# A change to a kernel

A Trainium2 kernel in raw Bass. Each change is traced through the code before it is run; then its result is given, and at the end why.

## The inputs

From the reference program:

~~~python
D_MODEL = 1024
BATCH = 1
SEQ = 512
DEPTH = 1
N_MEM = 256
EPS = 1e-6
GLA_HEADS = 4
GLA_DK = D_MODEL // (2 * GLA_HEADS)
GLA_DV = D_MODEL // GLA_HEADS
GLA_RANK = 16
GLA_GATE_NORM = 16.0
GLA_CHUNK = 64
DSA_HEADS = 8
DSA_KV_HEADS = 2
DSA_HD = D_MODEL // DSA_HEADS
IDX_HEADS = 8
IDX_DIM = 64
TOPK_MAX = 256
Q_BLOCK = 128
REL_BUCKETS = 32
REL_MAX_DIST = 128
X_HEADS = 4
X_HD = D_MODEL // X_HEADS
N_BRANCH = 3
SPLIT_SIZES = (
    GLA_HEADS * GLA_DK,
    GLA_HEADS * GLA_DK,
    GLA_HEADS * GLA_DV,
    GLA_RANK,
    GLA_HEADS * GLA_DV,
    DSA_HEADS * DSA_HD,
    DSA_KV_HEADS * DSA_HD,
    DSA_KV_HEADS * DSA_HD,
    IDX_HEADS * IDX_DIM,
    IDX_DIM,
    IDX_HEADS,
    DSA_HEADS * DSA_HD,
    X_HEADS * X_HD,
    X_HEADS * X_HD,
    N_BRANCH * D_MODEL,
)
W_IN_COLS = 11352
DEPTH_2 = 2
N_A_LAYERS = DEPTH_2 // 2
N_B_LAYERS = DEPTH_2 - N_A_LAYERS
HEAD_DIM = 64
ROPE_THETA = 10000.0
MLSTM_HEADS = 4
MLSTM_DQK = MLSTM_DV // 2
MLSTM_CHUNK = 64
def setup_inputs(seed=0):
    out = dict(first_inputs(seed))
    for name, value in second_inputs(seed + 1).items():
        if name != "x":
            out[name + "_2"] = value
    return out
def setup_inputs(seed=0):
    import zlib
    import numpy as np
    out = dict(_drawn_inputs(seed))
    spreads = {}
    factors = {'g_mem': 5.444,
     'g_mem_2': 3.64,
     'sinks_b_2': 27.334,
     'b_gla_a': 3.147,
     'g_gla': 2.872,
     'g_mlstm_out_2': 3.06,
     'g_kv_2': 8.0}
    for name, (base, spread) in spreads.items():
        noise = np.random.default_rng([zlib.crc32(name.encode()), seed]).standard_normal(out[name].shape)
        drawn = base * np.exp(spread * noise) if base else spread * noise
        out[name] = __import__('jax').numpy.asarray(drawn.astype(out[name].dtype))
    for name, factor in factors.items():
        out[name] = (out[name] * factor).astype(out[name].dtype)
    return out
~~~

## The kernel

This version passes the check below. Parts that the changes do not touch are left out, as marked.

~~~python
import math
from contextlib import ExitStack
import numpy as np
import concourse.bass as bass
from concourse import mybir
F32 = mybir.dt.float32
F32R = mybir.dt.float32r
I32 = mybir.dt.int32
U32 = mybir.dt.uint32
ALU = mybir.AluOpType
ACT = mybir.ActivationFunctionType
AX = mybir.AxisListType
P = 128
D = 1024
T = 512
NT = T // P
KT = D // P
C = 256
# ... lines 19 to 25 left out
X_H, X_HD = 4, 256
# ... lines 27 to 29 left out
MEM_H, MEM_HD = 4, 64
# ... lines 31 to 54 left out
        for half in range(2):
            order.append(6 * (block // 3) + 3 * half + block % 3)
    return order
SWA_ORDER = swa_columns()
# ... lines 59 to 117 left out
    def next(self, sem, by=1):
        self.at[sem.name] = self.at.get(sem.name, 0) + by
        self.eng.wait_ge(sem, self.at[sem.name])
    def link(self, instruction):
        self.links += 1
        instruction.then_inc(self.chain, 1)
        self.eng.wait_ge(self.chain, self.links)
def build(nc, stream, x_in, mem_in, mem2_in, consts, cols, gposts, wup, gmlb, pos_in, line, out):
    ctx = ExitStack()
    with ctx:
# ... lines 128 to 131 left out
            def place(tensor, at, shape, dt=F32):
                with ExitStack() as inner:
                    if at:
                        inner.enter_context(nc.sbuf_tensor(f"before_{tensor}", [P, int(at * 256)], F32))
                    return inner.enter_context(nc.sbuf_tensor(tensor, shape, dt))
# ... lines 137 to 145 left out
        small = sb("small", [P, 512])
        place, close = region("H", 32)
        hhi = place("hhi", 0, [P, KT, T], F32R)
        hlo = place("hlo", 16, [P, KT, T], F32R)
        o_ffn = place("o_ffn", 0, [P, NT, D])
        xn_ffn = place("xn_ffn", 16, [P, NT, D])
# ... lines 152 to 157 stand in the diff
        mo = place("mo", 28, [P, 2, T])
        close()
        place, close = region("XR", 16)
        X = place("X", 0, [P, NT, D])
# ... lines 162 to 169 left out
        place, close = region("R", 99)
# ... lines 171 to 240 left out
        rb = place("rb", 89, [P, NT, C])
        slg0 = place("slg0", 93, [P, 2, 2, C])
        memxb = place("memxb", 70, [P, 2, D])
        memjb = place("memjb", 62, [P, 2, D])
# ... lines 245 to 250 stand in the diff
        ahi = place("ahi", 0, [P, FFT, T], F32R)
        alo = place("alo", 44, [P, FFT, T], F32R)
# ... lines 253 to 259 stand in the diff
        u64 = K[:, K_U64:K_U64 + P]
        u128 = K[:, K_U128:K_U128 + P]
        ones = K[:, K_ONE:K_ONE + P]
        swa = K[:, K_SWA:K_SWA + C]
# ... lines 264 to 269 left out
        ss = small[:, 0:16]
        root = small[:, 16:32]
        rstd = small[:, 32:48]
        iwt = small[:, 48:80].rearrange("p (t h) -> p t h", t=NT)
        nmax = small[:, 80:88].rearrange("p (b t) -> p b t", b=2)
        psum_ = small[:, 340:348].rearrange("p (b t) -> p b t", b=2)
        prec = small[:, 360:368].rearrange("p (b t) -> p b t", b=2)
        top8 = small[:, 96:104]
        dec = small[:, 104:136].rearrange("p (h c) -> p h c", h=GLA_H)
        lgt = small[:, 136:168].rearrange("p (t g) -> p t g", t=NT)
        lex = small[:, 184:200].rearrange("p (t h) -> p t h", t=NT)
        lgf = small[:, 200:216].rearrange("p (t h) -> p t h", t=NT)
# ... lines 282 to 289 stand in the diff
        posi = small[:, 316:320].bitcast(I32)
        lden = small[:, 320:324]
        def seen(qt):
            return maskt[:, sum(MASK_COLS[:qt - 1]):sum(MASK_COLS[:qt])]
# ... lines 294 to 301 left out
        S = {}
# ... lines 303 to 310 left out
        for name in """x_loaded0 x_loaded1 x_loaded2 x_loaded3 vectors_loaded ident_loaded tables_loaded gate_w_loaded
# ... lines 312 to 316 left out
                score_masked lg_psum lg_ready p_exp p_norm p_turned pt_ready pv_psum o_copied o_sq o_sum o_root
# ... lines 318 to 325 left out
        def _(pe):
# ... lines 327 to 337 left out
            def gemm_features(hi, lo, groups=(0, P), tokens=T, arrival=None, between=None):
# ... lines 339 to 351 left out
            def gemm_tokens(hi, lo, width=C, tiles=NT, arrival=None, between=None):
                nonlocal n, m
                slot_begin()
                p = n % 2
                for t in range(tiles):
                    if between:
                        between(t)
                    out_ = PS[:, 2 * (m % 2) + t // 2, (t % 2) * C:(t % 2) * C + width]
                    for i, k in enumerate(row_order(m) if arrival is normed_twice else range(KT)):
                        if arrival and t == 0:
                            arrival(i)
                        last = three(out_, i, KT, (hi[:, k, t * P:t * P + P], lo[:, k, t * P:t * P + P]),
                                     (whi[:, p, k, 0:width], wlo[:, p, k, 0:width]))
                last.then_inc(slot_used[p], 1)
                n, m = n + 1, m + 1
# ... lines 367 to 407 left out
            def turn_normed(src, ready):
                stored()
                tiles = src.shape[1]
                for t in range(tiles):
                    w.next(ready)
                    for k in row_order(m):
                        last = nc.tensor.transpose(PS[:, k, t * P:t * P + P], src[:, t, k * P:k * P + P], ident)
# ... lines 415 to 423 left out
            def memory_pairs(q_, slot=None):
                def logits(u):
                    b = 0 if u else 4
                    for t in range(NT):
                        for i in range(2):
                            r = slice(MEM_HD * i, MEM_HD * i + MEM_HD)
                            last = nc.tensor.matmul(PS[:, b + 2 * i + t // 2, (t % 2) * C:(t % 2) * C + M],
                                                    q_[r, u, t * P:t * P + P], mk2[r, u, :], start=True, stop=True)
                            if t == NT - 1:
                                last.then_inc(S["lg_psum"], 1)
                def turn(h):
                    b = (0 if h // 2 else 4) + 2 * (h % 2)
                    w.next(S["p_norm"])
                    for j in range(2):
                        for t in range(NT):
                            last = nc.tensor.transpose(PS[:, b + j, t * P:t * P + P], xp2[:, h, t, j * P:j * P + P], ident)
# ... lines 440 to 449 left out
                logits(0)
# ... lines 451 to 453 left out
                logits(1)
                for h in range(3):
                    turn(h)
                values(0)
# ... lines 458 to 463 stand in the diff
                    pe.wait_ge(pair_free[query % 2], query // 2 + 1)
                    if h:
                        w.next(S["p_exp"])
                    for t in range(NT):
                        for i in range(2):
                            last = nc.tensor.matmul(PS[:, 4 + t // 2, (t % 2) * C:(t % 2) * C + M], xq[:, 2 * h + i, t * P:t * P + P],
                                                    mk[:, 2 * h + i, :], start=(i == 0), stop=(i == 1))
                    last.then_inc(S["lg_psum"], 1)
                def turn():
                    w.next(S["p_norm"])
                    if h:
                        w.next(S["o_copied"])
                    for j in range(2):
                        for t in range(NT):
                            last = nc.tensor.transpose(PS[:, 6 + j, t * P:t * P + P], xp[:, h % 2, t, j * P:j * P + P], ident)
# ... lines 479 to 486 left out
                return logits, turn, values
            def index_scores(qt, half):
                for h in range(4 * half, 4 * half + 4):
                    if qt > 1 or half:
# ... lines 491 to 494 left out
            def merge(beside=None, arrival=None, ahead=None):
                for c in range(4):
                    if c == 3 and ahead:
                        ahead()
                    gemm_features(hhi, hlo, between=beside if c == 0 else None)
# ... lines 500 to 504 left out
            gemm_features(hhi, hlo, groups=(0,), arrival=normed)
            gemm_features(hhi, hlo)
            pe.wait_ge(S["tables_loaded"], 16)
            pe.wait_ge(pair_free[0], 1)
            for t in range(NT):
                nc.tensor.transpose(PS[:, 4, t * 32:t * 32 + 32], spT[IDX_D:IDX_D + 32, t * P:t * P + P],
                                    ident[IDX_D:IDX_D + 32, IDX_D:IDX_D + 32])
            nc.tensor.matmul(PS[0:DSA_H, 5, 0:384], relb_v, hot, start=True, stop=True).then_inc(S["iw_turned"], 1)
            gemm_features(hhi, hlo)
# ... lines 514 to 615 left out
            def logits(u):
                pair_, qt = u // NT, u % NT
                if u:
                    w.next(S["lg_ready"])
                if qt == 0:
                    pe.wait_ge(pair_free[query_slot[pair_] % 2], query_slot[pair_] // 2 + 1)
                for i in range(2):
                    last = nc.tensor.matmul(PS[:, 4 + i, 0:(qt + 1) * P], dq[:, 2 * pair_ + i, qt * P:qt * P + P],
                                            dk[:, pair_ // 2, 0:(qt + 1) * P], start=True, stop=True)
                last.then_inc(S["lg_psum"], 1)
# ... lines 626 to 643 left out
            def units(first):
                def at(g, late):
# ... lines 646 to 648 left out
                    else:
                        turn(u)
                        if u + 1 < 4 * NT:
                            logits(u + 1)
                return at
            query_slot, value_slot = [m + 1, m + 3, m + 5, m + 7], m + 2
            gemm_features(hhi, hlo)
            gemm_features(hhi, hlo)
            gemm_tokens(hhi, hlo, between=lambda t: logits(0) if t == 2 else None)
            for c in range(7):
                gemm_features(hhi, hlo, between=units(2 * c))
# ... lines 660 to 662 left out
            def turn_memory():
                w.next(S["o_copied"])
                w.next(S["lg_ready"])
                w.next(S["p_exp"], 4 * NT)
                for t in range(2):
                    w.next(S["memn_ready"])
                    for k in range(KT):
                        last = nc.tensor.transpose(PS[:, 4 + k % 4, k // 4 * C + t * P:k // 4 * C + t * P + P],
                                                   memx[:, t, k * P:k * P + P], ident)
# ... lines 672 to 677 left out
            for c in range(4):
                gemm_tokens(cmhi, cmlo, tiles=2)
            heads = [cross_head(h, m + h) for h in range(X_H)]
            def cross_steps(c):
                def at(g, late):
                    q = 2 * g + late
                    if q == 1 and c < X_H:
# ... lines 685 to 687 left out
                    if q == 2 and c:
                        heads[c - 1][2]()
                return at
            gemm_features(hhi, hlo)
# ... lines 692 to 697 stand in the diff
            merge()
            def pair_split(i):
                if i % 2 == 0:
                    w.next(S["y_lo"])
            project(dhi, dlo, 4, pair_split)
            def feed_forward():
# ... lines 704 to 712 left out
                with pe.Fori(0, FFT // 2) as i:
                    for p, g, kk, mm in ((a, ga, ka, ma), (b, gb, kb, mb)):
                        pe.wait_ge(lo_ready[p], i + (kk + 1))
                        pe.wait_ge(pair_free[g], i + mm)
                        for j in range(2):
                            for at_, k in enumerate(order):
                                if p == a and j == 0 and at_ >= 2:
                                    pe.wait_ge(S["hlo_ready"], h0 + at_ - 1)
                                last = three(PS[:, 2 * g + j, :], at_, KT,
                                             (whi[:, p, k, j * P:j * P + P], wlo[:, p, k, j * P:j * P + P]),
                                             (hhi[:, k, :], hlo[:, k, :]))
# ... lines 724 to 748 left out
            for c in range(4):
# ... lines 750 to 755 left out
                elif c == 2:
                    w.next(S["logf_ready"])
                    nc.tensor.matmul(PS[:, 4, 0:16], u128, small[:, 200:216], start=True, stop=True).then_inc(S["cl_psum"], 1)
# ... lines 759 to 788 left out
            for k in range(6):
                if k >= 4:
                    w.next(S["y_lo"])
                for t in range(NT):
                    if k == 0:
                        w.next(S["hm_done"])
                    last = nc.tensor.transpose(PS[:, 4 + k % 4, t * P:t * P + P],
                                               hm[:, t].rearrange("p h d -> p (h d)")[:, k * P:k * P + P], ident)
# ... lines 797 to 803 left out
            gemm_tokens(hhi, hlo, arrival=normed_twice, between=lambda t: w.next(S["hlo_ready"]) if t == 2 else None)
# ... lines 805 to 808 left out
            def turn_rotated(src):
                b = other_pair()
                w.next(S["rope_done"])
                for j in range(2):
                    for t in range(NT):
                        last = nc.tensor.transpose(PS[:, b + j, t * P:t * P + P], src[:, t, j * P:j * P + P], ident)
                    last.then_inc(S["rope_turned"], 1)
            def turn_memory_half(first):
                b = other_pair()
                for t in range(2):
                    if first == 0:
                        w.next(S["memn_ready"])
                    for i in range(4):
                        last = nc.tensor.transpose(PS[:, b + i % 2, i // 2 * C + t * P:i // 2 * C + t * P + P],
                                                   memxb[:, t, (first + i) * P:(first + i) * P + P], ident)
                        if t:
                            last.then_inc(S["norm_turned"], 1)
            def logits(u):
                pair_, half = u // 2, u % 2
                if u:
                    w.next(S["lg_ready"])
                for t in (2 * half, 2 * half + 1):
                    k0, o0 = max(t - 1, 0) * P, 0 if t else P
                    for i in range(2):
                        r = slice(SW_HD * i, SW_HD * i + SW_HD)
                        last = nc.tensor.matmul(PS[:, 4 + i, (t % 2) * C + o0:(t % 2) * C + C], qrT[r, pair_, t * P:t * P + P],
                                                krT[r, pair_ // 3, k0:t * P + P], start=True, stop=True)
                last.then_inc(S["lg_psum"], 1)
            def turn(u):
                w.next(S["p_norm"])
                if u:
# ... lines 840 to 846 stand in the diff
                if u == 0:
                    pe.wait_ge(pair_free[value_slot % 2], value_slot // 2 + 1)
                for j, (t, b) in enumerate(swa_blocks(u % 2)):
                    for i in range(2):
                        h = SWA_ORDER[2 * (u // 2) + i]
# ... lines 852 to 864 left out
            def memory_turn(h):
                w.next(S["mp_norm"])
                for j in range(2):
                    for t in range(NT):
                        last = nc.tensor.transpose(PS[:, 2 * (h % 2) + j, t * P:t * P + P], xp2[:, h, t, j * P:j * P + P], ident)
# ... lines 870 to 878 left out
                last.then_inc(S["mpv_psum"], 1)
            gemm_tokens(bhi, blo, between=lambda t: turn_rotated(skr) if t == 3 else None)
            w.next(S["rot_copied"], 2)
# ... lines 882 to 898 stand in the diff
                    turn_rotated(skr)
            def beside_memory_queries(g, late):
                if late:
                    values(2 + g)
                    if g == 0:
# ... lines 904 to 923 stand in the diff
            w.next(S["rot_copied"], 2)
            gemm_features(bhi, blo, between=beside_memory_queries)
            w.next(S["hlo_ready"], 4)
            gemm_features(mhib, mlob, tokens=M, between=beside_memory_keys)
# ... lines 928 to 952 stand in the diff
            values(11)
            memory_turn(3)
            memory_values(1)
            w.next(S["lg_ready"])
# ... lines 957 to 962 left out
        def _(act):
            w = Waits(act, S["act_chain"])
            n = m = 0
            def copy(out_, in_, scale=1.0, func=ACT.Copy):
                return nc.scalar.activation(out_, in_, func, scale=scale)
# ... lines 968 to 986 left out
            def store_features(dst, c, scale=1.0, tokens=T):
                computed()
                taken(copy(dst[:, 2 * c:2 * c + 2, :], pair()[:, :, 0:tokens], scale))
            def store_tokens(dst, c, scale=1.0, tiles=NT, func=ACT.Copy):
                computed()
                taken(copy(dst[:, :, c * C:(c + 1) * C], pair_tokens()[:, 0:tiles, :], scale, func))
# ... lines 993 to 997 left out
            def row_root(src, junk, t, out_, signal):
                w.link(nc.scalar.activation(junk[:, t], src[:, t], ACT.Square, accum_out=ss[:, out_ + t:out_ + t + 1]))
                nc.scalar.activation(root[:, out_ + t:out_ + t + 1], ss[:, out_ + t:out_ + t + 1], ACT.Sqrt, bias=epsv,
                                     scale=1.0 / D).then_inc(S[signal], 1)
# ... lines 1002 to 1081 left out
            def row_exps(p, b, h):
                for t in range(NT):
                    last = nc.scalar.activation(p[:, t, :], PS[:, b + t // 2, (t % 2) * C:(t % 2) * C + C], ACT.Exp,
                                                bias=nmax[:, h % 2, t:t + 1], accum_out=psum_[:, h % 2, t:t + 1])
# ... lines 1086 to 1093 left out
            def cross_exps(h):
                w.next(S["lg_ready"])
                row_exps(xp[:, h % 2], 4, h).then_inc(S["p_exp"], 1)
# ... lines 1097 to 1102 left out
            def memory_pairs(dst, beside=None, slot=None):
                def bank(h):
                    return (0 if h // 2 else 4) + 2 * (h % 2)
                def exps(h):
                    w.next(S["lg_ready"])
                    row_exps(xp2[:, h], bank(h), h).then_inc(S["p_exp"], 1)
# ... lines 1109 to 1153 left out
            nc.scalar.activation(lscr[:, :, :], lscr[:, :, :], ACT.Ln, bias=1.0).then_inc(S["la_exp"], 1)
# ... lines 1155 to 1164 left out
            for h in range(GLA_H):
# ... lines 1166 to 1169 left out
                copy(ge[:, h % 2, 1, :], PS[:, 4 + h, :], -1.0 / GLA_NORM, ACT.Exp).then_inc(S["eb_ready"], 1)
# ... lines 1171 to 1206 left out
            def exps(u):
                w.next(S["lg_ready"])
                L = (u % NT + 1) * P
                for i in range(2):
                    last = nc.scalar.activation(lg[:, u % 2, i, 0:L], lg[:, u % 2, i, 0:L], ACT.Exp,
                                                bias=nmax[:, u % 2, i:i + 1], accum_out=psum_[:, u % 2, i:i + 1])
                last.then_inc(S["p_exp"], 1)
# ... lines 1214 to 1301 left out
            for c in range(4):
# ... lines 1303 to 1307 left out
                if c == 1:
# ... lines 1309 to 1313 left out
                    nc.scalar.activation(lex[:, :, :], lex[:, :, :], ACT.Ln, bias=1.0).then_inc(S["la_exp"], 1)
            w.next(S["lb_psum"])
            copy(Lb[:, :, :], PS[:, 4:8, :]).then_inc(S["lb_ready"], 1)
            for h in range(ML_H):
# ... lines 1318 to 1320 left out
                for s in range(NT):
                    for j in range(s, NT):
                        js = slice(j * P, j * P + P)
                        src, bias = (at[:, s, js], 0.0) if j == s else (Lb[:, h, js], bi[:, s, j, h:h + 1])
                        last = nc.scalar.activation(at[:, s, js], src, ACT.Exp, bias=bias)
# ... lines 1326 to 1331 left out
                for t in range(NT):
                    w.link(nc.scalar.activation(ljunk[:, :], hm[:, t, h, :], ACT.Square,
                                                accum_out=ss[:, 4 * t + h:4 * t + h + 1]))
            nc.scalar.activation(root[:, 0:16], ss[:, 0:16], ACT.Sqrt, bias=epsv, scale=1.0 / ML_DV).then_inc(S["hm_root"], 1)
# ... lines 1336 to 1344 left out
            for before, ks in ((0, row_order(m)[:1]), (1, row_order(m)[1:])):
                split_before = w.at[S["norm_turned"].name] + before
                upper(V_KV, hhi, ks)
# ... lines 1348 to 1359 left out
            def upper_half(first):
                b = 2 * ((m + 1) % 2)
                w.next(S["norm_turned"], 4)
                for i in range(4):
                    if i >= 2:
                        act.wait_ge(S["hlo_ready"], w.at[S["norm_turned"].name] - 4 + KT + i - 1)
                    k = first + i
                    copy(mhib[:, k, :], PS[:, b + i % 2, i // 2 * C:i // 2 * C + C], V[:, V_MEM1 + k:V_MEM1 + k + 1])\
# ... lines 1368 to 1380 stand in the diff
                w.next(S["p_turned"])
                blocks = len(swa_blocks(u % 2))
                copy(spt[:, :, 0:blocks, :], PS[:, 6:8, 0:blocks * P].rearrange("p i (b q) -> p i b q", q=P)).then_inc(S["pt_ready"], 1)
            def output(u):
                w.next(S["pv_psum"])
                q0 = 2 * P * (u % 2)
                for i in range(2):
                    h = SWA_ORDER[2 * (u // 2) + i]
                    r = slice(SW_HD * (h % 2), SW_HD * (h % 2) + SW_HD)
                    last = copy(so[r, h // 2, q0:q0 + 2 * P], PS[r, 6, 0:2 * P])
                last.then_inc(S["o_copied"], 1)
            def memory_exps(h):
                w.next(S["mlg_ready"])
                for t in range(NT):
                    last = nc.scalar.activation(xp2[:, h, t, :], PS[:, 2 * (h % 2) + t // 2, (t % 2) * C:(t % 2) * C + C], ACT.Exp,
                                                bias=nmaxm[:, h, t:t + 1], accum_out=psumm[:, h, t:t + 1])
                last.then_inc(S["mp_exp"], 1)
# ... lines 1398 to 1403 left out
            def output_pair(c, done):
                w.next(S["o_copied"], done)
                output_part(so, c, yhi[:, 2 * c:2 * c + 2, :])
# ... lines 1407 to 1412 left out
            exps(0)
            store_tokens(sv, 0)
            turned(0)
# ... lines 1416 to 1468 stand in the diff
            memory_turned(3)
            memory_output(1)
            w.next(S["mo_copied"], 2)
# ... lines 1472 to 1475 left out
        def _(dve):
# ... lines 1477 to 1487 left out
            def passed(count=1):
                nonlocal n, m
                for _ in range(count):
# ... lines 1491 to 1495 left out
            def norm_rows(t, src, dst, at_, roots, signal):
                w.next(roots)
                w.link(V_.reciprocal(rstd[:, at_ + t:at_ + t + 1], root[:, at_ + t:at_ + t + 1]))
                V_.tensor_scalar(dst[:, t], src[:, t], rstd[:, at_ + t:at_ + t + 1], None, ALU.mult).then_inc(signal, 1)
# ... lines 1500 to 1502 left out
            def lower(gain, hi, lo, ks=None):
                for k in ks or row_order(m):
                    w.next(S["hhi_ready"])
                    V_.scalar_tensor_tensor(lo[:, k, :], PS[:, k, 0:hi.shape[2]], V[:, gain + k:gain + k + 1],
                                            hi[:, k, :], ALU.mult, ALU.subtract).then_inc(S["hlo_ready"], 1)
            def take_output(o, c, banks, free):
                for half in (slice(0, 2), slice(2, 4)):
                    w.next(S["o_sq"], 2)
                    last = V_.tensor_tensor(o[:, half, c * C:(c + 1) * C], banks[:, half],
                                            gpost[:, c * C:(c + 1) * C].unsqueeze(1).broadcast_to([P, 2, C]), ALU.mult)
                last.then_inc(free, 1)
            def last_slot(o, normed, bank, more):
                nonlocal n
                w.link(V_.tensor_reduce(first_mean, part[:, :, 0:3], AX.X, ALU.add))
                V_.tensor_scalar(first_mean, first_mean, 1.0 / D, EPS, ALU.mult, ALU.add).then_inc(S["o_sum"], 1)
                for t in range(NT):
                    w.next(S["o_sq"])
                    V_.tensor_tensor(o[:, t, 3 * C:], PS[:, bank + t, 0:C], gpost[:, 3 * C:], ALU.mult).then_inc(S["last_free"], 1)
# ... lines 1521 to 1523 left out
                    V_.scalar_tensor_tensor(X[:, t], o[:, t], rstd[:, t:t + 1], X[:, t], ALU.mult, ALU.add).then_inc(S["x_new"], 1)
# ... lines 1525 to 1544 left out
            def output_lower(o, c):
                output_part(o, c, yhi[:, 2 * c:2 * c + 2, :], ylo[:, 2 * c:2 * c + 2, :])
            def z_products(o):
                for c in range(4):
                    oc = o[:, 2 * c:2 * c + 2, :]
                    dve.wait_ge(pair_free[m % 2], m // 2 + 1)
                    V_.tensor_tensor(oc, oc, ztmp[:, :, :], ALU.mult).then_inc(S["z_prod"], 1)
                    passed()
                    output_lower(o, c)
            def merge(branch, beside=None, ahead=None):
                nonlocal n, m
                for c in range(4):
# ... lines 1557 to 1564 left out
                    V_.tensor_tensor(gprod[:, :, :], pair(), gsig[:, :, :], ALU.mult).then_inc(pair_free[m % 2], 1)
                    dve.wait_ge(pair_free[m % 2], m // 2 + 1)
                    last = V_.tensor_tensor(mc, mc, gprod[:, :, :], ALU.add)
                    if branch == 2:
                        last.then_inc(S["merged_ready"], 1)
                    else:
                        w.link(last)
                    passed()
                    if branch == 2:
# ... lines 1574 to 1585 stand in the diff
                return V_.tensor_reduce(nmax[:, h % 2, :], PS[:, b:b + 2, :].rearrange("p b (u c) -> p (b u) c", u=2),
                                        AX.X, ALU.max, negate=True)
            def lower_memory():
                for k in range(KT):
                    w.next(S["hhi_ready"])
                    V_.scalar_tensor_tensor(cmlo[:, k, :], PS[:, 4 + k % 4, k // 4 * C:k // 4 * C + C], V[:, V_MEM + k:V_MEM + k + 1],
                                            cmhi[:, k, :], ALU.mult, ALU.subtract).then_inc(S["hlo_ready"], 1)
            def cross_softmax(h):
                w.next(S["lg_psum"])
                row_peaks(h, 4).then_inc(S["lg_ready"], 1)
                scale(h, xp[:, h % 2], NT)
            def memory_pairs(beside=None, slot=0):
                for u in range(2):
                    for h in (2 * u, 2 * u + 1):
                        w.next(S["lg_psum"])
                        row_peaks(h, (0 if u else 4) + 2 * (h % 2)).then_inc(S["lg_ready"], 1)
                    for h in (2 * u, 2 * u + 1):
                        scale(h, xp2[:, h], NT)
# ... lines 1604 to 1608 left out
                w.next(S["p_turned"], MEM_H)
            def index_sum(qt, half):
                score = seen(qt)
                for h in range(4 * half, 4 * half + 4):
                    w.next(S["relu_ready"])
                    r_, iw = relu[:, h % 4, 0:(qt + 1) * P], iwt[:, qt, h:h + 1]
                    if h == 0:
                        last = V_.tensor_scalar(score, r_, iw, None, ALU.mult)
                    else:
                        last = V_.scalar_tensor_tensor(score, r_, iw, score, ALU.mult, ALU.add)
                    last.then_inc(S["relu_used"], 1)
                    w.next(S["relu_used"])
            def take(qt, rounds, first=False, last=False):
# ... lines 1622 to 1626 left out
                if last:
                    w.link(V_.tensor_scalar(seen(qt), seen(qt), TAKEN, NEG, ALU.not_equal, ALU.mult))
# ... lines 1629 to 1631 left out
            lower(V_PRE, hhi, hlo)
# ... lines 1633 to 1635 left out
            V_.tensor_scalar(iwt, PS[:, 4, 0:128].rearrange("p (t c) -> p t c", t=NT)[:, :, 16:24],
                             IDX_H ** -0.5, IDX_D ** -0.5, ALU.mult, ALU.mult).then_inc(S["special_ready"], 1)
# ... lines 1638 to 1655 left out
            for h in range(GLA_H):
# ... lines 1657 to 1662 left out
                V_.tensor_tensor(gq[:, h, :], gq[:, h, :], up, ALU.mult).then_inc(S["gk_ready"], 1)
# ... lines 1664 to 1700 left out
            def z_gain(c):
                for v in range(2):
                    V_.scalar_tensor_tensor(go[:, 2 * c + v, :], go[:, 2 * c + v, :], V[:, V_GLA + v:V_GLA + v + 1],
                                            zbuf[:, 2 * c + v, :], ALU.mult, ALU.mult).then_inc(S["z_gain"], 1)
# ... lines 1705 to 1709 left out
            V_.reciprocal(rstd16, root[:, 0:16]).then_inc(S["gla_rstd"], 1)
# ... lines 1711 to 1715 left out
            for h in range(GLA_H):
                w.next(S["z_gain"], 2)
                gh = go[:, 2 * h:2 * h + 2, :]
                V_.tensor_tensor(gh, gh, PS[:, 4 + h, :].unsqueeze(1).broadcast_to([P, 2, T]), ALU.mult).then_inc(S["z_prod"], 1)
# ... lines 1720 to 1724 left out
            for c in range(4):
# ... lines 1726 to 1728 left out
                V_.tensor_tensor(merged[:, 2 * c:2 * c + 2, :], pair(), gsig4[:, c], ALU.mult).then_inc(pair_free[m % 2], 1)
# ... lines 1730 to 1733 left out
            def peaks(u):
                heads, qt = 2 * (u // NT), u % NT
                w.next(S["lg_psum"])
                L = (qt + 1) * P
                near = min(L, C)
                l_ = lg[:, u % 2, :, 0:L]
                mask = seen(qt) if qt else dcm
                w.link(V_.tensor_tensor(l_, PS[:, 4:6, 0:L], mask.unsqueeze(1).broadcast_to([P, 2, L]), ALU.add))
                w.link(V_.tensor_tensor(l_[:, :, L - near:L], l_[:, :, L - near:L], tbias[:, heads:heads + 2, C - near:C], ALU.add))
                V_.tensor_reduce(nmax[:, u % 2, 0:2], l_, AX.X, ALU.max, negate=True).then_inc(S["lg_ready"], 1)
            def spread(u):
                scale(u, lg[:, u % 2, :, 0:(u % NT + 1) * P], 2)
            def z_product(c):
# ... lines 1747 to 1749 left out
                V_.tensor_tensor(oc, oc, ztmp[:, :, :], ALU.mult).then_inc(S["z_prod"], 1)
# ... lines 1751 to 1778 left out
            def feed_forward(gain, loads, more=True):
# ... lines 1780 to 1786 left out
                with dve.Fori(0, FFT // 2) as i:
# ... lines 1788 to 1791 left out
                    V_.tensor_tensor(fa[:, :, :], PS[:, 2 * pu:2 * pu + 2, :], fs[:, :, :], ALU.mult).then_inc(pair_free[pu], 1)
                    dve.wait_ge(pair_free[pu], i + ((m + 1) // 2 + 1))
                    V_.tensor_copy(small[:, 336:337], fa[:, 0, 0:1]).then_inc(S["ffn_a"], 1)
# ... lines 1795 to 1821 left out
            V_.tensor_tensor(lgt, PS[:, 4, 0:32].rearrange("p (t g) -> p t g", t=NT),
                             V[:, V_BG:V_BG + 8].unsqueeze(1).broadcast_to([P, NT, 8]), ALU.add).then_inc(S["gate_soft"], 1)
            w.next(S["gate_abs"])
            V_.tensor_scalar(lgt, lgt, SOFTCAP, None, ALU.mult).then_inc(S["gate_exp"], 1)
# ... lines 1826 to 1866 left out
            for t in range(NT):
                for h in range(ML_H):
                    last = V_.scalar_tensor_tensor(hm[:, t, h, :], hm[:, t, h, :], rstd16[:, 4 * t + h:4 * t + h + 1],
                                                   lo[:, t, h * ML_DV:(h + 1) * ML_DV], ALU.mult, ALU.mult)
# ... lines 1871 to 1879 left out
            for ks in (row_order(m)[:1], row_order(m)[1:]):
                lower(V_KV, hhi, hlo, ks)
# ... lines 1882 to 1887 left out
            w.link(V_.tensor_tensor(ang, posf.unsqueeze(2).broadcast_to([P, NT, 32]),
                                    inv.unsqueeze(1).broadcast_to([P, NT, 32]), ALU.mult))
            for j in range(2):
                w.link(V_.tensor_scalar(ki, ang, 1.0 / (2 * math.pi), 0.25 * (1 - j), ALU.mult, ALU.add))
                w.link(V_.tensor_copy(kf, ki))
                w.link(V_.scalar_tensor_tensor(arg, kf, -TURN[0], ang, ALU.mult, ALU.add))
                w.link(V_.scalar_tensor_tensor(arg, kf, -TURN[1], arg, ALU.mult, ALU.add))
                w.link(V_.scalar_tensor_tensor(arg, kf, -TURN[2], arg, ALU.mult, ALU.add))
                if j == 0:
                    w.link(V_.tensor_scalar(arg, arg, math.pi / 2, None, ALU.add))
                V_.tensor_scalar(cs[:, j], arg, PI_IN, -PI_IN, ALU.min, ALU.max).then_inc(S["rope_arg"], 1)
                w.next(S["rope_sin"])
            V_.memset(slg0[:, :, 0, 0:P], 0.0)
            w4 = "p t (h a d) -> p t h a d"
            xc, xs = (b_.rearrange(w4, a=2, d=32) for b_ in (ra, rb))
            def rotate_products(src, slot):
                dve.wait_ge(pair_free[slot % 2], slot // 2 + 1)
                x = src.rearrange(w4, a=2, d=32)
                cos = cs[:, 0].unsqueeze(2).broadcast_to([P, NT, 8, 32])
                sin = cs[:, 1].unsqueeze(2).broadcast_to([P, NT, 4, 32])
                V_.tensor_tensor(ra[:, :, :].rearrange("p t (h d) -> p t h d", d=32), src.rearrange("p t (h d) -> p t h d", d=32),
                                 cos, ALU.mult)
                V_.tensor_tensor(xs[:, :, :, 0, :], x[:, :, :, 1, :], sin, ALU.mult)
                w.link(V_.tensor_tensor(xs[:, :, :, 1, :], x[:, :, :, 0, :], sin, ALU.mult))
            def rotate_sums(dst, turned=0):
                if turned:
                    w.next(S["rope_turned"], turned)
                y = dst.rearrange(w4, a=2, d=32)
                V_.tensor_tensor(y[:, :, :, 0, :], xc[:, :, :, 0, :], xs[:, :, :, 0, :], ALU.subtract)
                V_.tensor_tensor(y[:, :, :, 1, :], xc[:, :, :, 1, :], xs[:, :, :, 1, :], ALU.add).then_inc(S["rope_done"], 1)
# ... lines 1918 to 1926 stand in the diff
                else:
                    V_.tensor_tensor(l_[:, :, 0, P:C], ps_[:, :, 0, P:C], swa[:, P:C].unsqueeze(1).broadcast_to([P, 2, P]), ALU.add)
                    w.link(V_.tensor_tensor(l_[:, :, 1, :], ps_[:, :, 1, :], swa.unsqueeze(1).broadcast_to([P, 2, C]), ALU.add))
                    V_.tensor_reduce(peak[:, :, 0], l_[:, :, 0, P:C], AX.X, ALU.max, negate=True)
# ... lines 1931 to 1937 stand in the diff
                                 AX.X, ALU.max, negate=True).then_inc(S["mlg_ready"], 1)
            def memory_scale(h):
                w.next(S["mp_exp"])
                w.link(V_.reciprocal(precm[:, h, :], psumm[:, h, :]))
                V_.tensor_tensor(xp2[:, h], xp2[:, h], precm[:, h, :].unsqueeze(2).broadcast_to([P, NT, M]), ALU.mult)\
                    .then_inc(S["mp_norm"], 1)
            def lower_half(first):
                b = 2 * ((m + 1) % 2)
                for i in range(4):
                    w.next(S["hhi_ready"])
                    k = first + i
                    V_.scalar_tensor_tensor(mlob[:, k, :], PS[:, b + i % 2, i // 2 * C:i // 2 * C + C], V[:, V_MEM1 + k:V_MEM1 + k + 1],
                                            mhib[:, k, :], ALU.mult, ALU.subtract).then_inc(S["hlo_ready"], 1)
            rotate_products(sk[:, :, :], m)
            rotate_sums(skr[:, :, :])
            passed()
            rotate_products(sq[:, 0], m)
            rotate_sums(sqra[:, :, :])
            passed()
            norm_memory(memxb)
            passed()
# ... lines 1959 to 1966 stand in the diff
            peaks(2)
            spread(2)
# ... lines 1969 to 2005 stand in the diff
            project(4, xn, 4)
            feed_forward(V_FFN1, 5, more=False)
        @block.gpsimd
        def _(pool):
            w = Waits(pool, S["pool_chain"])
            def gain(i):
                if i:
                    pool.wait_ge(S["x_new"], NT * i)
                pool.dma_start(gpost[:, :], gposts[i:i + 1, :].broadcast_to([P, D])).then_inc(S["gpost_loaded"], 16)
# ... lines 2015 to 2022 left out
            pool.dma_start(bass.AP(line.tensor, 0, [[LINE_HEAD, DSA_H], [LINE + 1, P], [1, 384]]),
                           linet[:, :].unsqueeze(1).broadcast_to([DSA_H, P, 384])).then_inc(S["line_stored"], 16)
# ... lines 2025 to 2035 left out
            w.next(S["o_copied"], X_H)
# ... lines 2037 to 2039 left out
            pool.dma_start(gmb[:, :], gmlb.broadcast_to([P, 768])).then_inc(S["gml_loaded"], 16)
# ... lines 2041 to 2104 left out
        for name, row, tiles, column, width, place in pieces:
# ... lines 2106 to 2137 left out
~~~

## The check

Each version is built for the chip and then run in the instruction-level simulator with its race detector on. The run must end, and the outputs must be finite and agree with the reference within bounds. A version can fail by a data race, a semaphore race, a deadlock, NaN or inf, wrong values, a read of memory that it has not written, or a refusal by the build. The simulator fills memory that was never written with NaN and refuses most reads of bytes that still belong to an earlier tile. The race detector takes semaphore waits and drains, with what follows from them, as order. Queue order serves between TensorE's matmuls and transposes, except in the row-tile case below; on another engine it does not order a compute instruction's write after an earlier compute instruction's read, whatever the distance. It also counts as data races, when nothing orders them, two engines on one PSUM bank and 32-partition quadrant, reads included; two matmuls from different row tiles of one tiling mode into one bank and quadrant; and two Pool instructions in which different Q7 cores both read or both write the same 16 partitions, the cores being counted from each operand's start partition. A wait on an engine's compute instruction covers its earlier compute instructions. Most reads of SBUF or PSUM bytes last written under another tensor's name are refused, padding included.

## Change 1, to the kernel above

~~~diff
--- before.py
+++ after.py
@@ -152,6 +152,7 @@
         mlob = place("mlob", 0, [P, KT, M], F32R)
         mhib = place("mhib", 8, [P, KT, M], F32R)
         slg1 = place("slg1", 16, [P, 2, 2, C])
+        slg2 = place("slg2", 20, [P, 2, 2, C])
         spt = place("spt", 24, [P, 2, 4, P])
         xp2 = place("xp2", 0, [P, MEM_H, NT, M])
         xpt2 = [place("xpt2a", 16, [P, 2, 2, T]), place("xpt2b", 0, [P, 2, 2, T])]
@@ -245,6 +246,7 @@
         so = place("so", 62, [P, 6, T])
         skr = place("skr", 81, [P, NT, C])
         krT = place("krT", 85, [P, 2, T])
+        slg_first = place("slg_first", 66, [P, 2, 2, C])
         sqra = place("sqra", 32, [P, NT, C])
         xpt1 = [place("xpt1a", 32, [P, 2, T]), place("xpt1b", 81, [P, 2, T])]
         cs = place("cs", 97, [P, 2, NT, 32])
@@ -253,7 +255,7 @@
         fa = place("fa", 88, [P, 2, T])
         fs = place("fs", 92, [P, 2, T])
         close()
-        slg = [slg0, slg1]
+        slg = [slg0, slg_first, slg2] + [slg0, slg1, slg2] * 3
         PS = ctx.enter_context(nc.psum_tensor("PS", [P, 8, 512], F32))
         low = slice(IDX_D, BIAS_ROW + 1)
         ident = K[:, K_ID:K_ID + P]
@@ -282,8 +284,8 @@
         bi = small[:, 216:280].rearrange("p (s j h) -> p s j h", s=4, j=4)
         rstd16 = small[:, 280:296]
         nsink = small[:, 296:308]
-        esink = small[:, 352:360].rearrange("p (b t) -> p b t", b=2)
         nmaxm, psumm, precm = (small[:, i:i + 16].rearrange("p (h t) -> p h t", h=MEM_H) for i in (384, 400, 416))
+        nmaxs, psums, precs, esink = (small[:, i:i + 12].rearrange("p (b j) -> p b j", b=3) for i in (432, 444, 456, 468))
         part = small[:, 368:384].rearrange("p (t c) -> p t c", t=NT)
         first_mean = small[:, 324:328]
         posf = small[:, 312:316]
@@ -458,6 +460,7 @@
                 turn(3)
                 values(1)
                 w.next(S["p_exp"], MEM_H)
+                w.next(S["lg_ready"], MEM_H)
                 w.next(S["o_copied"], 2)
             def cross_head(h, query):
                 def logits():
@@ -692,6 +695,7 @@
             for c in range(X_H + 1):
                 gemm_features(hhi, hlo, between=cross_steps(c))
             w.next(S["p_exp"])
+            w.next(S["lg_ready"], X_H)
             w.next(S["o_copied"])
             gemm_features(hhi, hlo)
             gemm_features(hhi, hlo)
@@ -840,7 +844,7 @@
                     w.next(S["o_copied"])
                 for i in range(2):
                     for j, (t, b) in enumerate(swa_blocks(u % 2)):
-                        last = nc.tensor.transpose(PS[:, 6 + i, j * P:j * P + P], slg[u % 2][:, i, t % 2, b * P:b * P + P], ident)
+                        last = nc.tensor.transpose(PS[:, 6 + i, j * P:j * P + P], slg[u][:, i, t % 2, b * P:b * P + P], ident)
                 last.then_inc(S["p_turned"], 1)
             def values(u):
                 w.next(S["pt_ready"])
@@ -882,17 +886,17 @@
             gemm_tokens(bhi, blo, between=lambda t: turn_rotated(sqra) if t == 3 else None)
             w.next(S["rot_copied"], 2)
             value_slot = m
-            gemm_tokens(hhi, hlo, between=lambda t: logits(0) if t == 1 else None)
+            gemm_tokens(hhi, hlo, between=lambda t: logits(t // 2) if t % 2 else None)
             def beside_queries(t):
                 if t == 0:
                     turn(0)
-                    logits(1)
+                    logits(2)
                 elif t == 1:
                     values(0)
                     turn_memory_half(0)
                 elif t == 2:
                     turn(1)
-                    logits(2)
+                    logits(3)
                 else:
                     values(1)
                     w.next(S["hlo_ready"], 4)
@@ -904,20 +908,20 @@
                         turn_memory_half(4)
                 else:
                     turn(2 + g)
-                    logits(3 + g)
+                    logits(4 + g)
             def beside_memory_keys(g, late):
                 if g == 0:
                     if late:
                         values(4)
                     else:
                         turn(4)
-                        logits(5)
+                        logits(6)
                 elif not late:
                     turn_rotated(sqra)
             def beside_memory_values(t):
                 if t == 0:
                     turn(5)
-                    logits(6)
+                    logits(7)
                 else:
                     values(5)
             gemm_tokens(bhi, blo, between=beside_queries)
@@ -928,25 +932,24 @@
             w.next(S["rot_copied"], 2)
             gemm_tokens(mhib, mlob, tiles=2, between=beside_memory_values)
             turn(6)
-            logits(7)
+            logits(8)
             stored()
             memory_logits(0)
             values(6)
             turn(7)
-            logits(8)
+            logits(9)
             values(7)
             turn(8)
-            logits(9)
+            logits(10)
             memory_turn(0)
             values(8)
             memory_turn(1)
             turn(9)
-            logits(10)
+            logits(11)
             memory_values(0)
             values(9)
             memory_logits(1)
             turn(10)
-            logits(11)
             values(10)
             turn(11)
             memory_turn(2)
@@ -1368,13 +1371,13 @@
                         .then_inc(S["hhi_ready"], 1)
             def exps(u):
                 w.next(S["lg_ready"])
-                pair_, half = u // 2, u % 2
+                pair_, half, b = u // 2, u % 2, u % 3
                 for i in range(2):
                     h = SWA_ORDER[2 * pair_ + i]
                     for t in range(2):
-                        j, l_ = 2 * i + t, slg[half][:, i, t, 0 if half or t else P:C]
-                        nc.scalar.activation(l_, l_, ACT.Exp, bias=nmax[:, half, j:j + 1], accum_out=psum_[:, half, j:j + 1])
-                    last = nc.scalar.activation(esink[:, half, 2 * i:2 * i + 2], nmax[:, half, 2 * i:2 * i + 2], ACT.Exp,
+                        j, l_ = 2 * i + t, slg[u][:, i, t, 0 if half or t else P:C]
+                        nc.scalar.activation(l_, l_, ACT.Exp, bias=nmaxs[:, b, j:j + 1], accum_out=psums[:, b, j:j + 1])
+                    last = nc.scalar.activation(esink[:, b, 2 * i:2 * i + 2], nmaxs[:, b, 2 * i:2 * i + 2], ACT.Exp,
                                                 bias=V[:, V_SINK + h:V_SINK + h + 1])
                 last.then_inc(S["p_exp"], 1)
             def turned(u):
@@ -1416,53 +1419,53 @@
             exps(1)
             output(0)
             upper_half(0)
+            exps(2)
             turned(1)
-            exps(2)
             output(1)
+            exps(3)
             rotated(qrT[:, 2:4])
             store_tokens(sq[:, 2], 0, SW_HD ** -0.5)
             turned(2)
-            exps(3)
             output(2)
             upper_half(4)
+            exps(4)
             turned(3)
-            exps(4)
             output(3)
+            exps(5)
             store_features(mqb, 0, MEM_HD ** -0.5)
             turned(4)
-            exps(5)
             output(4)
+            exps(6)
             rotated(qrT[:, 4:6])
             store_features(mk2, 0, tokens=M)
             turned(5)
-            exps(6)
             output(5)
+            exps(7)
+            output_pair(0, 6)
             store_tokens(mv2, 0, tiles=2)
             turned(6)
-            exps(7)
             output(6)
-            output_pair(0, 7)
+            exps(8)
             memory_exps(0)
             turned(7)
-            exps(8)
             output(7)
+            exps(9)
             memory_exps(1)
             turned(8)
-            exps(9)
             output(8)
+            exps(10)
             memory_turned(0)
             memory_turned(1)
             turned(9)
-            exps(10)
+            exps(11)
             memory_output(0)
             output(9)
+            memory_exps(2)
             turned(10)
-            exps(11)
             output(10)
-            output_pair(1, 4)
-            memory_exps(2)
+            memory_exps(3)
             turned(11)
-            memory_exps(3)
+            output_pair(1, 5)
             memory_turned(2)
             output(11)
             output_pair(2, 1)
@@ -1574,12 +1577,9 @@
                         w.next(S["y_hi"])
                         V_.tensor_tensor(dlo[:, 2 * c:2 * c + 2, :], mc, dhi[:, 2 * c:2 * c + 2, :], ALU.subtract)\
                             .then_inc(S["y_lo"], 1)
-            def scale(u, p, count, sink=False):
+            def scale(u, p, count):
                 w.next(S["p_exp"])
                 sums, r = psum_[:, u % 2, 0:count], prec[:, u % 2, 0:count]
-                if sink:
-                    w.link(V_.tensor_tensor(r, sums, esink[:, u % 2, :], ALU.add))
-                    sums = r
                 w.link(V_.reciprocal(r, sums))
                 V_.tensor_tensor(p, p, r.unsqueeze(2).broadcast_to([P, count, p.shape[2]]), ALU.mult).then_inc(S["p_norm"], 1)
             def row_peaks(h, b):
@@ -1918,9 +1918,9 @@
                 w.next(S["rope_done"])
             def peaks(u):
                 w.next(S["lg_psum"])
-                half, h = u % 2, SWA_ORDER[2 * (u // 2)]
-                l_, ps_ = slg[half], PS[:, 4:6, :].rearrange("p i (t c) -> p i t c", t=2)
-                peak = nmax[:, half, :].rearrange("p (i t) -> p i t", i=2)
+                half, b, h = u % 2, u % 3, SWA_ORDER[2 * (u // 2)]
+                l_, ps_ = slg[u], PS[:, 4:6, :].rearrange("p i (t c) -> p i t c", t=2)
+                peak = nmaxs[:, b, :].rearrange("p (i t) -> p i t", i=2)
                 if half:
                     w.link(V_.tensor_tensor(l_[:, :, :, :], ps_, swa.unsqueeze(1).unsqueeze(1).broadcast_to([P, 2, 2, C]), ALU.add))
                     w.link(V_.tensor_reduce(peak, l_[:, :, :, :], AX.X, ALU.max, negate=True))
@@ -1931,7 +1931,12 @@
                     w.link(V_.tensor_reduce(peak[:, :, 1], l_[:, :, 1, :], AX.X, ALU.max, negate=True))
                 V_.tensor_tensor(peak, peak, nsink[:, h:h + 4:3].unsqueeze(2).broadcast_to([P, 2, 2]), ALU.min).then_inc(S["lg_ready"], 1)
             def spread(u):
-                scale(u, slg[u % 2][:, :, :, :].rearrange("p i t c -> p (i t) c"), 4, True)
+                w.next(S["p_exp"])
+                b = u % 3
+                p = slg[u][:, :, :, :].rearrange("p i t c -> p (i t) c")
+                w.link(V_.tensor_tensor(precs[:, b, :], psums[:, b, :], esink[:, b, :], ALU.add))
+                w.link(V_.reciprocal(precs[:, b, :], precs[:, b, :]))
+                V_.tensor_tensor(p, p, precs[:, b, :].unsqueeze(2).broadcast_to([P, 4, C]), ALU.mult).then_inc(S["p_norm"], 1)
             def memory_peaks(h):
                 w.next(S["mlg_psum"])
                 V_.tensor_reduce(nmaxm[:, h, :], PS[:, 2 * (h % 2):2 * (h % 2) + 2, :].rearrange("p b (u c) -> p (b u) c", u=2),
@@ -1959,8 +1964,8 @@
             peaks(0)
             rotate_products(sq[:, 1], m - 1)
             spread(0)
+            peaks(1)
             rotate_sums(skr[:, :, :], 2)
-            peaks(1)
             passed()
             spread(1)
             lower_half(0)
@@ -1969,37 +1974,37 @@
             peaks(3)
             passed()
             rotate_products(sq[:, 2], m - 1)
+            rotate_sums(sqra[:, :, :], 2)
             spread(3)
-            rotate_sums(sqra[:, :, :], 2)
             lower_half(4)
             peaks(4)
             spread(4)
+            peaks(5)
             passed()
-            peaks(5)
             spread(5)
+            peaks(6)
             passed()
-            peaks(6)
             spread(6)
+            peaks(7)
+            output_lower(so, 0)
             passed()
-            peaks(7)
+            spread(7)
+            peaks(8)
             memory_peaks(0)
             memory_peaks(1)
-            spread(7)
-            output_lower(so, 0)
-            peaks(8)
-            memory_scale(0)
             spread(8)
             peaks(9)
-            memory_scale(1)
+            memory_scale(0)
             spread(9)
             peaks(10)
+            memory_scale(1)
             spread(10)
+            peaks(11)
             memory_peaks(2)
             memory_peaks(3)
-            peaks(11)
             spread(11)
+            memory_scale(2)
             output_lower(so, 1)
-            memory_scale(2)
             memory_scale(3)
             output_lower(so, 2)
             output_part(mo, 0, yhi[:, 6:8, :], ylo[:, 6:8, :])
~~~

### Trace

1. Hunks in order.
- Region H: `slg2` placed at 20, 4 KiB (2·2·256·4 bytes), so 20–24.
- Region R: `slg_first` placed at 66, so 66–70.
- `slg` becomes a 12-entry list indexed by u.
- `small`: old `esink` removed; `nmaxs, psums, precs, esink` at 432, 444, 456, 468, each 12 columns.
- PE: two added `w.next(S["lg_ready"], ...)`, in `memory_pairs` and after the cross heads.
- PE `turn` reads `slg[u]`; every `logits(u)` moves one step earlier.
- ACT `exps` uses `slg[u]` and statistics slot `u % 3`; the ACT order changes.
- DVE `scale` loses `sink`; `peaks` and `spread` use the new names; the DVE order changes.

2. Placement. The list gives u=0 `slg0`, 1 `slg_first`, 2 `slg2`, 3 `slg0`, 4 `slg1`, 5 `slg2`, and so on to 11 `slg2`. `slg2` lies between `slg1` (16–20) and `spt` (24–28). It is inside `hlo` (16–32) and `xpt2a` (2·2·512·4 = 8 KiB, 16–24). `slg_first` lies inside `so` (62–74) and `memjb` (62–70). The `small` columns 432–480 follow `precm` (416–432) and fit in 512. Nothing grows.

3. Meaning of `lg_ready` on PE. `next` counts per engine. The layer's `logits(u)` does `if u: w.next(S["lg_ready"])`. Before the change PE's count lagged the semaphore by the `row_peaks` increments it never waited on: X_H = 4 in `cross_softmax`, MEM_H = 4 in `memory_pairs`. The two added waits make that up, so `logits(u)` now waits on the increment of `peaks(u-1)`, the last reader of banks 4–5. Are the added waits satisfiable? The preceding `p_exp` waits cover ACT exps, each of which waited on the same `lg_ready` value, so they pass at once. The final `w.next(S["lg_ready"])` takes `peaks(11)`: 11 waits in logits plus one equals 12 increments.

4. First trips on PE. In `gemm_tokens(hhi, hlo, ...)`, t=1 gives `logits(0)` and t=3 gives `logits(1)`, which waits on `peaks(0)`. DVE `peaks(0)` needs only `logits(0)`. `peaks(1)` writes `slg_first`, not region H, while the t=3 matmuls still read `hlo`. `logits(2)` is issued in `beside_queries(0)`, after every matmul of that gemm. The Trainium skill, PSUM — Partial Sum Buffer, states that matmuls complete in program order, so its `lg_psum` increment orders `peaks(2)`'s write of `slg2` after the reads of `hlo`.

5. `slg_first` against its neighbours. `memjb` is a junk target of ACT's `row_root`; DVE's `norm_memory(memxb)` waits on those roots before `peaks(0)`, though the call lines are left out. The `so` bytes 66–70 are `so[:, 2:4, :]`. `SWA_ORDER` runs 0,3,1,4,2,5 for the first six heads by the printed formula. `output(0)` has h=0 and h=3, hence `so[.., 0]` and `so[.., 1]`, bytes 62–66: no overlap. `output(1)` is the same pair. `output(2)` writes h=4, `so[.., 2]`, at 66. It waits `pv_psum` of `values(2)`, after `turn(1)`, the last reader of `slg_first`. ACT's `turned(1)` has also waited on `p_turned`. Closed.

6. Which bytes of `slg2` are written? u=2 has half = 0, so `peaks(2)` takes the else branch:
`V_.tensor_tensor(l_[:, :, 0, P:C], ...)` and `V_.tensor_tensor(l_[:, :, 1, :], ...)`.
Columns `[:, :, 0, 0:P]` are not written. `exps(2)` uses `slg[u][:, i, t, 0 if half or t else P:C]`, which for t=0 is again P:C only. These are 2 × 128 floats per partition, at byte offsets 0–512 and 2048–2560 of `slg2`.

7. Who reads them? `spread(u)` takes `p = slg[u][:, :, :, :]` and runs `V_.tensor_tensor(p, p, precs..., ALU.mult)` over [P, 4, C], the whole tile. In the passing code every even u used `slg0`, which the line `V_.memset(slg0[:, :, 0, 0:P], 0.0)` fills for this reason. The diff adds no memset for `slg2`, and the name is new, so the left-out lines of the earlier version cannot write it. u=2 is the first use of `slg2`. At `spread(2)` those bytes were last written as `hlo` by `lower(V_KV, hhi, hlo, ks)`, or under another earlier name of region H. The check refuses most reads of bytes last written under another tensor's name.

8. The same question for `slg1`. Its first use is now u=4, half = 0; before, it served only odd u, where `peaks` writes the full tile. `spread(4)` reads `slg1[:, :, 0, 0:P]` with the same fault, later. For `slg0`: u=0 has the memset, u=3 writes it in full, u=6 reads old probabilities under its own name, which is legal. Whether `turn` skips that block depends on `swa_blocks`, left out.

9. Is `spread(2)` reached? DVE order: `peaks(0)`, `rotate_products(sq[:, 1], m - 1)`, `spread(0)`, `peaks(1)`, `rotate_sums(skr, 2)`, `passed()`, `spread(1)`, `lower_half(0)`, `peaks(2)`, `spread(2)`. ACT order: `exps(0)`, `store_tokens(sv)`, `turned(0)`, `exps(1)`, `output(0)`, `upper_half(0)`, `exps(2)`. PE: `turn(0)` needs `spread(0)`; `logits(2)` needs `peaks(1)`; `values(0)` needs `turned(0)`; `turn_memory_half(0)` feeds `upper_half(0)`, which interleaves with `lower_half(0)`. `peaks(2)` follows, then `exps(2)`, then `spread(2)`. `exps(2)` now precedes `turned(1)`, yet `peaks(2)` needs nothing from `turned(1)`: `logits(2)` was issued before `turn(1)`. No cycle appears up to this point.

10. Races before that point? `nmaxs`, `psums`, `precs`, `esink` slot b are first written by `peaks(u)`, `exps(u)` and `spread(u)`, each before its reader through `lg_ready`, `p_exp` or `w.link`. In `spread`, the add, the in-place reciprocal and the multiply are separated by `w.link`. `peaks(1)` writes a different tile from the unlinked multiply of `spread(0)`. The operands in these statistics slots are fp32 in SBUF on DVE or ACT, as legal as slices at multiples of 4 bytes.

11. Later places, briefly. `peaks(3)` writes `slg0`, last read by `turn(0)`, which precedes `logits(3)` on PE. Middle trip: `peaks(7)` writes `slg1`, read by `turn(4)`, issued before `logits(7)`. Last trip: `peaks(11)` writes `slg2`, read by `turn(8)`, before `logits(11)`. The `o_copied` counts on ACT become 6 + 5 + 1 = 12, equal to 7 + 4 + 1. `output_pair(0, 6)` needs heads 0–3, finished by `output(5)`. `xpt2a` overlaps `slg1` and `slg2`, but the lines that use `xpt2a` and `xpt2b` are left out.

12. Weighing. The build should accept the kernel, and no race or cycle shows before unit 2. The read in `spread(2)` of `slg2[:, :, 0, 0:P]`, never written under that name, occurs on every schedule and ranks first. The same read of `slg1` in `spread(4)` ranks second, and any later overlap with `xpt2a` is only possible. The version is expected to stop on a refused read of bytes holding another tensor's data.

Verdict before the run: it reads memory that it has not written, or goes out of bounds (chance of passing: 4 in 100).

### Result

The version read memory that it had not written, or went out of bounds.

~~~text
RuntimeError: Attempt to read data for sbuf tensor slg2 (id: 25) accessed memory that's potentially conflicting with
  - hlo (line 136, 
~~~

## Why change 1 failed

Another version passed the same check. Against the failing version:

~~~diff
--- before.py
+++ after.py
@@ -1925,6 +1925,8 @@
                     w.link(V_.tensor_tensor(l_[:, :, :, :], ps_, swa.unsqueeze(1).unsqueeze(1).broadcast_to([P, 2, 2, C]), ALU.add))
                     w.link(V_.tensor_reduce(peak, l_[:, :, :, :], AX.X, ALU.max, negate=True))
                 else:
+                    if u in (2, 4):
+                        V_.memset(l_[:, :, 0, 0:P], 0.0)
                     V_.tensor_tensor(l_[:, :, 0, P:C], ps_[:, :, 0, P:C], swa[:, P:C].unsqueeze(1).broadcast_to([P, 2, P]), ALU.add)
                     w.link(V_.tensor_tensor(l_[:, :, 1, :], ps_[:, :, 1, :], swa.unsqueeze(1).broadcast_to([P, 2, C]), ALU.add))
                     V_.tensor_reduce(peak[:, :, 0], l_[:, :, 0, P:C], AX.X, ALU.max, negate=True)
~~~

The rule comes from the check and its message: most reads of bytes last written under another tensor's name are refused.

`slg2` is placed at 20 in region H, inside `hlo` (16 to 32). Its first use is u=2, an even unit, so `peaks` takes the else branch, which writes `l_[:, :, 0, P:C]` and `l_[:, :, 1, :]` and skips `[:, :, 0, 0:P]`. The message does not name the instruction. By the printed code the first reader of the skipped columns is the multiply in `spread(2)`, which reads `p = slg[u][:, :, :, :]` whole, including 2 × 128 floats per partition last written as `hlo`.

In the earlier kernel every even unit used `slg0`, covered by `V_.memset(slg0[:, :, 0, 0:P], 0.0)`, and `slg1` served odd units, which write the full tile.

The repair adds `V_.memset(l_[:, :, 0, 0:P], 0.0)` for `u in (2, 4)`: the first uses of `slg2` and `slg1`. It removes the foreign read at both places.

Harm on a chip is likely absent but is not settled by printed code (not run). At u=6, 8 and 10 those columns hold leftover probabilities in the repaired version (in the earlier kernel `slg0` served only even units, so they stayed zero), which suggests that `turn` skips them for even units. The deciding `swa_blocks` is left out.

The trace in hindsight. Steps 6 and 7 decided it: the else branch leaves `[:, :, 0, 0:P]` unwritten and `spread(2)` reads the whole tile. Step 1 overstates one point: `logits(0)` does not move, since it is issued at t=1 of `gemm_tokens(hhi, hlo, ...)` in both versions. The message settles step 7's open point: the earlier owner is `hlo`. Step 8's second fault, `slg1` at u=4, is not reported by the run; the passing version clears it with the same memset. The pass also shows that the `xpt2a` overlap of step 11 raises no refusal in the simulator. Step 5 rested on left-out lines for `memjb` and on a partly printed `swa_columns`; step 8's question on `swa_blocks` stays open.

To carry over. When a change adds buffers to a rotation or alters which trips land on which buffer, list the columns that each buffer's first trip writes and compare them with its widest read. A one-time memset covers only the tensor it names.
